# A change to a kernel

A Trainium2 kernel in raw Bass. Each change is traced through the code before it is run; then its result is given, and at the end why.

## The inputs

From the reference program:

~~~python
D_MODEL = 1024
BATCH = 1
SEQ = 256
DEPTH = 2
GRID_W = 64
CTX_LEN = 256
N_MIXERS = 2
N_A_LAYERS = (DEPTH + 1) // 2
N_B_LAYERS = DEPTH // 2
D_FF = 2816
N_MOD = 9
EPS = 1e-6
ROPE_BASE = 10000.0
Q_BLOCK = 128
NEG_INF = -1e30
A_HEADS = 8
A_HEAD_DIM = 64
A_V_DIM = 2 * A_HEAD_DIM
A_QKV_COLS = 3 * A_HEADS * A_V_DIM
A_WIDTH = A_HEADS * A_V_DIM
B_Q_HEADS = 16
B_KV_HEADS = 4
B_HEAD_DIM = 64
B_GROUP = B_Q_HEADS // B_KV_HEADS
B_QKV_COLS = (B_Q_HEADS + 2 * B_KV_HEADS) * B_HEAD_DIM
B_WIDTH = B_Q_HEADS * B_HEAD_DIM
WINDOW = 128
BAND_BLOCK = 128
N_BRANCH = 4
A_HEADS_2 = 4
A_HEAD_DIM_2 = 128
A_WIDTH_2 = A_HEADS_2 * A_HEAD_DIM_2
IDX_HEADS = 4
IDX_DIM = 64
TOPK_MAX = 256
CB_WIDTH = 512
CB_CONV = 31
CC_WIDTH = 512
CC_CONV = 3
SB_HEADS = 4
SB_HEAD_DIM = 128
SB_WIDTH = SB_HEADS * SB_HEAD_DIM
FFN_CONV = 3
ROPE_THETA = 500000.0
ROT_FRACTION_DIV = 4
BLOCK_Q = 128
NORM_EPS = 1e-6
N_IN = sum(SPLIT_SIZES)
_drawn_inputs = setup_inputs
def setup_inputs(seed=0):
    out = dict(first_inputs(seed))
    for name, value in second_inputs(seed + 1).items():
        if name != "x":
            out[name + "_2"] = value
    return out
def setup_inputs(seed=0):
    import zlib
    import numpy as np
    out = dict(_drawn_inputs(seed))
    spreads = {}
    factors = {'b_q_gain': 6.836,
     'b_k_gain': 6.495,
     'b_sink': 8.0,
     'g_qa_2': 7.305,
     'g_ka_2': 6.951,
     'g_kidx_2': 3.006,
     'cb_conv_b_2': 2.858,
     'cb_ln_b_2': 5.791}
    for name, (base, spread) in spreads.items():
        noise = np.random.default_rng([zlib.crc32(name.encode()), seed]).standard_normal(out[name].shape)
        drawn = base * np.exp(spread * noise) if base else spread * noise
        out[name] = __import__('jax').numpy.asarray(drawn.astype(out[name].dtype))
    for name, factor in factors.items():
        out[name] = (out[name] * factor).astype(out[name].dtype)
    return out
~~~

## The kernel

This version passes the check below. Parts that the changes do not touch are left out, as marked.

~~~python
import math
from collections import Counter
import numpy as np
import concourse.bass as bass
from concourse import mybir
from concourse.alu_op_type import AluOpType as ALU
F32 = mybir.dt.float32
F32R = mybir.dt.float32r
I32 = mybir.dt.int32
ACT = mybir.ActivationFunctionType
AX = mybir.AxisListType.X
P = 128
D = 1024
KC = D // P
SEQ = 256
CTX = 256
BOTH = SEQ + CTX
DEPTH = 2
D_FF = 2816
PARTS = (slice(0, SEQ), slice(SEQ, BOTH))
FC = D_FF // P
HALF = FC // 2
# ... lines 23 to 42 left out
RING = 3
RAWS = 4
SLOT = KC * 2 * P
# ... lines 46 to 86 left out
    half = HD // 4
# ... lines 88 to 91 left out
    for to, of, n in axial_swaps():
# ... lines 93 to 136 left out
        half = rot // 2
# ... lines 138 to 146 left out
    def __init__(self, name, n, kc, cols, src, by, dmas=1, first=0):
        self.name, self.n, self.kc, self.cols, self.src, self.by = name, n, kc, cols, src, by
        self.dmas, self.first = dmas, first
class Unit:
    def __init__(self, run, j):
        self.run, self.j, self.at = run, j, run.first + j
        self.t0 = run.t0 + j
        self.slot = self.t0 % RING
        self.low = self.t0 % RAWS
        self.count = self.t0 + 1
        self.out = run.f0 + j + 1
def build(nc, x_t, vecs, consts, positions, cond_rows, ada_first, ada_t, pre_wi, pre_wo, post_wi, post_wo, a_w_qkv, a_w_o, b_w_qkv, b_w_o,
# ... lines 159 to 169 left out
    unit_done, hi_ready, lo_ready = (nc.alloc_semaphore(n) for n in ("unit_done", "hi_ready", "lo_ready"))
    stages, counts = [], {}
    units, psum_users, program, ada_units, chunks = [], [], [], [], []
    turns, turns_landed = {}, [0, 0]
    class Stage:
        def __init__(self, kind, run=None, N=SEQ, h=None, name=None, l=None, gate=None, gain=None, waits=(), x=None, ready=None,
                     after=None, mod=None, layer=None, which=None, wi=None, wo=None, dim=None, dest=None, ch0=0, rot=None, cos=None,
                     sin=None, tiles=None, items=(), scale=None, v=None, out=None, per=None,
                     pair=None, i=None, filler=None, steps=(), conv=None, next=None, early=0, runs=(), beside=(), late=(), pos=0, ahead=None):
            self.late, self.behind, self.angles, self.taps = late, None, None, None
            self.pos, self.select, self.centre, self.late_from = pos, None, None, None
            self.tail = stages[-1] if stages and stages[-1].kind == "heads" else None
            self.opens = stages[-1] if stages and stages[-1].kind == "norm" else None
            self.deferred, self.raw, self.again = None, False, None
            self.leads = None
            self.beside, self.ahead, self.follows, self.begun = beside, ahead, None, 0
            self.kind, self.run, self.N, self.h, self.name, self.l, self.x = kind, run, N, h, name, l, x
            self.gate, self.gain, self.waits, self.ready, self.after, self.mod = gate, gain, waits, ready, after, mod
            self.layer, self.which, self.wi, self.wo, self.pair = layer, which, wi, wo, pair
            self.dim, self.dest, self.ch0, self.rot, self.cos, self.sin = dim, dest, ch0, rot, cos, sin
# ... lines 190 to 195 stand in the diff
            for name, n in events.items():
                counts[name] = counts.get(name, 0) + n
            return self
    def add(run, filler=()):
        run.t0 = len(units)
        units.extend((run, j) for j in range(run.n))
        run.free = "psum_read_" + run.by
        run.f0 = counts.get(run.free, 0)
        psum_users.extend((run.free, run.f0 + j + 1) for j in range(run.n))
        counts[run.free] = run.f0 + run.n
        for j in range(run.n):
            program.extend(("chunk", a.first + k) for a, k in share_of(filler, j, run.n))
# ... lines 208 to 212 left out
    def ada(which):
        run = Run("ada", len(which) * PER_MOD, ADA_K, ADA_COLS, ada_src, None)
        run.t0 = 0
        ada_units.extend((run, j) for j in range(run.n))
        s = Stage("ada", layer=0, which=which, run=run)
# ... lines 218 to 231 left out
        return s.takes(ada_done=run.n, ada_rows=2 * len(which), ada_turned=len(which), mods_summed=len(which),
                       mods_ready=sum(w in (1, 2, 4, 7, 8) for w in which))
    def mods(layer, which):
        s = Stage("mods", layer=layer, which=which)
        s.first = len(chunks)
        s.steps = [(w, c) for w in which for c in range(KC)]
        chunks.extend((layer, w * KC + c) for w, c in s.steps)
        return s.takes(dot_done=2 * len(s.steps), mods_kept=len(which), mods_ready=sum(w in (1, 2, 4, 7, 8) for w in which))
# ... lines 240 to 244 left out
    def statistics(N, after):
        s = Stage("statistics", N=N, after=after)
        s.parts = PARTS if after is not None and N == BOTH else (slice(0, N),)
        per = 0 if after is None else after.run.cols // P
        sums = KC + 2 * per * (len(s.parts) - 1)
        return s.takes(squares_ready=sums, square_added=sums, square_summed=len(s.parts), log_ready=len(s.parts),
                       rstd_ready=len(s.parts), lat_done=len(s.parts) - 1 and 2, lat_kept=len(s.parts) - 1 and 2)
    def norm(N, after, mod=None, gain=None, before="ffn_in", raw=False):
# ... lines 253 to 256 left out
        s.takes(h_lo=n, h_hi_act=n)
# ... lines 258 to 270 left out
    def ffn(N, wi, wo, gate, fills=((), (), (), ())):
        for half in range(2):
            filler = [mods(layer, which) for layer, which in fills[2 * half]]
            wi_run = add(Run("wi", HALF, KC, 2 * P, two_of(wi, half * HALF * P, wi, D_FF + half * HALF * P), "dve", 2), filler)
            first = Stage("ffn_in", N=N, run=wi_run, h=norms[-1], filler=filler).takes(silu_ready=HALF, act_hi=HALF, act_lo=HALF)
# ... lines 276 to 279 left out
    def head_units(run, N, dim, dest, ch0, rot, cos, sin, gain, name=None):
# ... lines 281 to 290 left out
        u.takes(head_tables=1 if gain and rot else 0, head_kept=n, head_squares=n if dim else 0, head_sums=n if dim else 0,
                head_log=n if dim else 0, head_rstd=n if dim else 0, head_rotated=n if rot else 0, head_cos=n, head_summed=n, head_done=n)
# ... lines 293 to 295 left out
    def plan_layer0():
        first = statistics(BOTH, None)
        ada(range(0, 2)).first = first
        program.append(("begin", 0))
        norm(BOTH, None, mod=(0, 0))
        x = ffn(BOTH, pre_wi[0], pre_wo[0], (0, 2), fills=([(0, range(2, 4))], [(0, range(4, 5))], [(0, range(5, 8))], []))
        norm(BOTH, x, mod=(0, 1), before="heads")
# ... lines 303 to 309 left out
        s.takes(scores_ready=2 * NI, score_max=NI, neg_max=NI, probs_ready=2 * NI, prob_sums=NI,
                prob2_scaled=NI, attn_ready=NI, attn_turned=NI, turned_copied=NI, out_head=A_HEADS, out_kept=A_HEADS,
                lam_step=4, lam_exp=1, out_squares=A_HEADS, out_sums=A_HEADS, out_log=A_HEADS, out_rstd=A_HEADS, out_full=A_HEADS, out_hi=A_HEADS, out_ready=A_HEADS)
        run = add(Run("dwo", 4, KC, 2 * P, cols_of(a_w_o[0], 0, 2 * P), "dve"))
        x = Stage("proj", run=run, N=BOTH, gate=(0, 5), x="h", ready=("out_ready", s.b["out_ready"]))
        x.begun, s.before = KC - 1, x
        norm(BOTH, x, mod=(0, 2))
        return ffn(BOTH, post_wi[0], post_wo[0], (0, 8),
                   fills=([(0, range(8, 9)), (1, range(0, 1))], [(1, range(1, 2))], [(1, range(2, 5))], []))
    def plan_layer1(x):
        norm(BOTH, x, mod=(1, 0))
        x = ffn(BOTH, pre_wi[1], pre_wo[1], (1, 2), fills=([(1, range(5, 7))], [], [(1, range(7, 9))], []))
        norm(BOTH, x, mod=(1, 1), before="heads")
# ... lines 323 to 330 left out
        s.takes(s_tables=3, s_scores=n, s_max=n, s_neg=n, s_shift=n, s_probs=2 * n, s_sink=n, s_total=n,
                s_rcp=n, s_attn=2 * n, s_turned=2 * n, s_copied=2 * n, s_chunk=n // 2, s_hi=n // 2, s_out=n // 2)
        run = add(Run("gwo", 4, KC, 2 * P, cols_of(b_w_o[0], 0, 2 * P), "dve"))
        x = Stage("proj", run=run, N=SEQ, gate=(1, 5), x="h", ready=("s_out", s.b["s_out"]))
        norm(SEQ, x, mod=(1, 2))
        first = len(stages)
# ... lines 337 to 340 left out
    def plan_second(l, x):
# ... lines 342 to 348 left out
        g.takes(glu_sig=4, glu_kept=2, conv_pad=1, conv_first=2 * CB_TAPS, conv_steps=CB_TAPS, conv_steps_product=CB_TAPS - 1)
# ... lines 350 to 353 left out
        c.takes(cc_gate=4, cc_pad=1, cc_steps=CC_TAPS, cc_steps_product=CC_TAPS - 1, cc_full=4, cc_hi=4, cc_out=4)
# ... lines 355 to 367 left out
        sel.takes(iw_turned=1, iw_kept=1, idx_scores=nt, idx_relu=2 * nt, idx_sum=nt * HEADS2, top_steps=nt * 22, sel_mask=nt)
# ... lines 369 to 372 left out
        def gates_of(i, first=0, n=4):
            return add(Run("gate", n, KC, 2 * P, cols_of(w, OFF["gate"] + i * D + first * 2 * P, 2 * P), "act", first=first))
        def branch_of(i, wo, first=0, n=4):
# ... lines 376 to 386 left out
        a.takes(s_scores=HEADS2, s_masked=HEADS2, s_neg=HEADS2, s_probs=nt * HEADS2, s_rcp=HEADS2, s_attn=nt * HEADS2,
                s_turned=HEADS2, s_copied=HEADS2, s_chunk=HEADS2, s_hi=HEADS2, s_out=HEADS2)
# ... lines 389 to 396 left out
        oc = Stage("branch", run=whole_branch_of(w_oc), x="oc", pos=1, l=l, late=(oc_gates, od_gates),
                   waits=[("cc_out", c.b["cc_out"] + 4), (od_gates.run.free, od_gates.run.f0 + 2)]).takes(merged=4, late_gates=4, gated_half=2)
        ob_gates = Stage("gates", run=gates_of(1), i=1, pos=3, l=l, h=h, waits=[(oc.run.free, oc.run.f0 + 2)])
        od = Stage("branch", run=whole_branch_of(w_od), x="od", pos=2, l=l, waits=[("od_out", t.b["od_out"] + HEADS2)]).takes(merged=4, gated_half=2)
# ... lines 401 to 403 left out
        n.takes(ln_sum=1, ln_mean=1, ln_mid=4, ln_sq=4, ln_var=1, ln_log=1, ln_rstd=1, ln_out=4, ln_act=4, ln_hi=4, ob_out=4)
# ... lines 405 to 407 left out
        for st, per, at_most in ((g, 2, 4), (c, 2, 12), (q_heads, 1, 2), (v, 1, 2), (a, 1, 4), (ob_gates, 4, CB_TAPS)):
# ... lines 409 to 413 left out
        run = add(Run("merge", 4, KC, 2 * P, cols_of(w_merge[l], 0, 2 * P), "dve"))
        x = Stage("proj", run=run, N=SEQ, x="h", ready=("m_lo", m.b["m_lo"]))
        norm(SEQ, x, gain=f"g_ffn{l}", before="conv_in", raw=True)
        for half in range(2):
            wi_run = add(Run("wi", HALF, KC, 2 * P, two_of(w_gate[l], half * HALF * P, w_up[l], half * HALF * P), "dve", 2))
            f = Stage("conv_in", run=wi_run, l=l, i=half, h=norms[-1], x="raw")
            f.takes(cin_pad=1, gated=HALF, tap0=HALF, tap1=HALF, tap2=HALF, silu_ready=HALF, act_hi=HALF, act_lo=HALF)
            wo_run = add(Run("wd", KC, HALF, P, cols_of(w_down[l], 0, P, half * HALF, HALF), "dve"))
            x = Stage("proj", run=wo_run, N=SEQ, x="act", ready=("act_lo", f.b["act_lo"]))
# ... lines 423 to 428 left out
    def place(name, shape, where=None, dt=F32):
        n = 1
        for d in shape:
            n *= d
        if where is None:
            where = at[0]
            at[0] += (n * 4 + 63) // 64 * 64
        t = nc.alloc_sbuf_tensor_at(name, [P, n], dt, offset=where)
        return t[:, :] if len(shape) == 1 else t[:, :].rearrange("p (a n) -> p a n", a=shape[0])
    raw = [place(f"raw{i}", (SLOT,)) for i in range(RAWS)]
    w_lo = [place(f"w_lo{i}", (SLOT,), base + i * SLOT * 4, F32R) for i in range(RAWS)]
    w_hi = [place(f"w_hi{i}", (SLOT,), dt=F32R) for i in range(RING)]
    chunk_at = at[0]
    chunk_w = [place(f"chunk_w{i}", (D,)) for i in range(2)]
# ... lines 443 to 449 stand in the diff
    stats = place("stats", (64,))
    pos_i = place("pos_i", (1, SEQ), chunk_at, I32)
    rot_gain = place("rot_gain", (2, P))
    ident_r = place("ident_r", (P,), chunk_at + SEQ * 4, F32R)
    band_r = place("band_r", (2 * SEQ,), chunk_at + SEQ * 4 + P * 4, F32R)
    arena = at[0]
# ... lines 456 to 462 stand in the diff
    branch = {n: tuple(over(f"{n}_{half}", 16 + 8 * i + 4 * k, (4, SEQ), F32R) for k, half in enumerate(("hi", "lo")))
              for i, n in enumerate(("oa", "ob", "oc", "od"))}
    turned_qk, turned_gk = place("turned_qk", (4, SEQ), chunk_at), over("turned_gk", 20, (4, SEQ))
    cb_in, cb_sum = place("cb_in", (4, SEQ + CB_TAPS - 1), chunk_at), over("cb_sum", 28, (4, SEQ))
    cc_b, cc_sum = over("cc_b", 32, (4, SEQ)), over("cc_sum", 36, (4, SEQ))
    cb_product, cc_product = over("cb_product", 36, (4, SEQ)), place("cc_product", (4, SEQ), chunk_at + 5 * 1024)
    cc_in = over("cc_in", 40, (4, SEQ + CC_TAPS - 1))
    iq, ik, iw_sb = over("iq", 44.25, (2, SEQ)), over("ik", 46.25, (1, SEQ)), over("iw_sb", 47.25, (2, HEADS2))
    iw_rows = over("iw_rows", 24, (SEQ,))
    spare = [place(f"spare{i}", (KC, BOTH), h_at + i * KC * BOTH * 4)[:, :, SEQ:BOTH] for i in range(2)]
    sqk, aq, ak = spare[0], spare[1][:, 0:4, :], spare[1][:, 4:8, :]
    merged = spare[1]
    raw_hi, raw_lo = h_hi[:, :, SEQ:BOTH], h_lo[:, :, SEQ:BOTH]
# ... lines 476 to 478 left out
    def tmp(name, at_kb, shape, dt=F32):
        return place(name, shape, temp + int(at_kb * 1024), dt)
# ... lines 481 to 503 left out
    ps = [nc.alloc_psum_tensor(f"ps{i}", [P, 2, 512], F32) for i in range(RING)]
# ... lines 505 to 523 left out
    S = {name: nc.alloc_semaphore(name) for name in counts}
    pos_landed = nc.alloc_semaphore("pos_landed")
    turn_landed = [nc.alloc_semaphore(f"turn_landed{i}") for i in range(2)]
    x_landed, vec_landed, early_landed, con_landed, out_stored, cond_cleared, cond_ready, cond_landed, cond_all_ready = (
        nc.alloc_semaphore(n) for n in ("x_landed", "vec_landed", "early_landed", "con_landed", "out_stored", "cond_cleared",
# ... lines 529 to 531 left out
    for kind, n in program:
# ... lines 533 to 543 left out
    for i, (kind, n) in enumerate(whole_loads):
        per_slot[i % RAWS] += 16 * (units[n] if kind == "unit" else ada_units[n])[0].dmas
# ... lines 546 to 549 left out
    def raw_of(kind, n):
        i = n if kind == "ada" else len(ada_units) + n
        return raw[i % RAWS], landed_sem[i % RAWS], landed[i]
    def next_split(u):
        return Unit(*split_unit(u.t0 + 2)) if u.t0 + 2 < len(units) else None
    def split_unit(t):
        run, j = units[t]
        return run, j
    BUF = dict(qk=qk, gq=gq, gk=gk, aq=aq, ak=ak, iq=iq, ik=ik)
    VALUES = dict(v=v_lat, gv=gv)
    XS_VALUES = dict(av=0, sv=4)
    def values_of(name, k, cols):
        if name in VALUES:
            return VALUES[name][:, k, cols]
        at_col = SEQ + cols.start % SEQ
# ... lines 565 to 570 stand in the diff
        two, nm = 2 * ((s.b["head_done"] + i) % 2), s.run.cols // P
        return (turned_qk if s.dest == "qk" else turned_gk)[:, two:two + nm, :]
    def oa_of(chunk):
        return tuple(t[:, chunk, 0:SEQ] for t in branch["oa"])
    def waits_of(eng, s):
        for name, count in s.waits:
            eng.wait_ge(S[name], count)
    block = nc.Block()
    with block:
        @block.sync
        def _(sp):
            def turn(t):
                s, j, _ = turns[t]
                g = s.b["head_done"] + j
                two, nm = 2 * (g % 2), s.run.cols // P
# ... lines 586 to 589 left out
                for to, of, n in axial_swaps():
                    sp.dma_start(o[to:to + n], kept[of:of + n, two:two + nm, 0:SEQ]).then_inc(turn_landed[g % 2], 16)
            sp.dma_start(vec_sb, vecs[:, :]).then_inc(vec_landed, 16)
            sp.dma_start(con_sb[:, 0:EARLY_CON], consts[:, 0:EARLY_CON]).then_inc(early_landed, 16)
            sp.dma_start(xs, x_t.rearrange("(c p) n -> p c n", p=P)).then_inc(x_landed, 16)
            for kind, n in loads:
                if kind == "chunk":
                    layer, at_f = chunks[n]
                    if n >= 2:
                        sp.wait_ge(S["dot_done"], 2 * n - 2)
                    sp.dma_start(chunk_w[n % 2], ada_t[layer][at_f * P:(at_f + 1) * P, :]).then_inc(chunk_landed[n % 2], 16)
                    continue
                if kind == "unit" and n >= RAWS:
                    sp.wait_ge(unit_done, n - RAWS + 1)
# ... lines 604 to 607 left out
                if (kind, n) == ("unit", positions_at):
                    sp.wait_ge(S["dot_done"], 2 * len(chunks))
# ... lines 610 to 615 left out
                for c0, src in run.src(j):
                    sp.dma_start(dst[:, :, c0:c0 + src.shape[2]], src).then_inc(landing, 16)
                if (kind, n) == ("unit", 2):
# ... lines 619 to 621 left out
            sp.dma_start(out.rearrange("(c p) n -> p c n", p=P), xs[:, :, 0:SEQ]).then_inc(out_stored, 16)
            sp.wait_ge(out_stored, 16)
        @block.tensor
        def _(pe):
            def open_unit(u, half=None):
                pe.wait_ge(lo_ready if half is None else half, u.count)
                if u.t0 >= RING:
                    free, count = psum_users[u.t0 - RING]
                    pe.wait_ge(S[free], count)
            def weights(buf, u, k, m0, width):
                at_k = k * u.run.cols + m0
                return buf[:, at_k:at_k + width]
            def products(u, x, tok, k, m, o=None):
                o = ps[u.slot][:, m, tok] if o is None else o
                hi = weights(w_hi[u.slot], u, k, m * P, P)
                x_hi, x_lo = x
# ... lines 638 to 643 stand in the diff
                    open_unit(u)
                first = ready is not None and u.j == 0
                blocks = range(run.cols // P)
                for k, m in [(k, m) for k in range(begun, run.kc) for m in blocks] if first else [(k, m) for m in blocks for k in range(run.kc)]:
                    if first and m == 0:
                        pe.wait_ge(S[ready[0]], ready[1] + k + 1)
                    last = products(u, x, slice(0, N), k, m)
                last.then_inc(unit_done, 1)
            def part(u, x, tok, ready=None, between=None):
                blocks = range(u.run.cols // P)
                for k in range(u.run.kc):
                    if ready is not None:
                        pe.wait_ge(S[ready[0]], ready[1] + k + 1)
                    for m in blocks:
                        last = products(u, x, tok, k, m)
# ... lines 659 to 661 left out
            def rounded_first(u, x, tok, between=None):
                blocks = range(u.run.cols // P)
                open_unit(u, hi_ready)
                for k in range(KC):
                    for m in blocks:
                        o, hi = ps[u.slot][:, m, tok], weights(w_hi[u.slot], u, k, m * P, P)
# ... lines 668 to 677 left out
            def square_sums(st, p):
                tok = st.parts[p]
                per = 0 if st.after is None else st.after.run.cols // P
                pe.wait_ge(S["square_added"], st.b["square_added"] + KC + 2 * per * p)
# ... lines 682 to 684 left out
            def first_opening(u, v, x, name, count):
                blocks, (lat, ctx) = range(u.run.cols // P), PARTS
                def by_hi(w, k):
                    for m in blocks:
                        o, hi = ps[w.slot][:, m, lat], weights(w_hi[w.slot], w, k, m * P, P)
# ... lines 690 to 709 left out
                for k in range(KC):
                    pe.wait_ge(S[name], count + KC + k + 1)
                    for w in (u, v):
                        for m in blocks:
                            last = products(w, x, ctx, k, m)
                        if k == KC - 1:
                            last.then_inc(unit_done, 1)
            def opening(s, x):
# ... lines 718 to 723 left out
                if s.N == BOTH:
# ... lines 725 to 728 left out
                    part(u, x, PARTS[1], (name, count + KC)).then_inc(unit_done, 1)
                    part(v, x, PARTS[1]).then_inc(unit_done, 1)
                    return
                if norm.deferred is not None:
                    open_unit(u)
                    part(u, x, PARTS[0], (name, count)).then_inc(unit_done, 1)
                    rounded_first(v, x, PARTS[0], (1, norm.st, 1)).then_inc(unit_done, 1)
                    return
                open_unit(u)
                if norm.raw:
                    part(u, x, PARTS[0], (name, count)).then_inc(unit_done, 1)
                    square_sums(norm.st, 0)
                    open_unit(v)
                    part(v, x, PARTS[0]).then_inc(unit_done, 1)
# ... lines 743 to 745 left out
                def with_low(k):
                    pe.wait_ge(S[name], count + k + 1)
                    for w in (u, v):
# ... lines 749 to 751 left out
                        if k == KC - 1:
                            last.then_inc(unit_done, 1)
# ... lines 754 to 763 left out
            def ending(s, x):
# ... lines 765 to 769 left out
                apart(u, x, 1, s.next.st).then_inc(unit_done, 1)
                apart(v, x, 1).then_inc(unit_done, 1)
# ... lines 772 to 778 left out
            def beside(s, n, m):
                st, u = s.beside[n]
                run = u.run
                x_hi, x_lo = x_of(st)
# ... lines 783 to 789 left out
                for k in range(run.kc):
                    hi = weights(w_hi[u.slot], u, k, m * P, P)
                    if chunked:
                        pe.wait_ge(S[st.ready[0]], st.ready[1] + k + 1)
# ... lines 794 to 796 left out
                if m == 1:
                    last.then_inc(unit_done, 1)
# ... lines 799 to 801 left out
            def ada_step(s, k):
                kind, j, bank_i, before = s.steps[k]
# ... lines 804 to 834 left out
            def dense_run(s):
                ready = s.h[:2] if s.again is not None else s.h if s.ready is None else s.ready
                x, start, end = x_of(s), 0, s.run.n
                waits_of(pe, s)
                if s.opens is not None:
                    opening(s, x)
                    start = 2
                if s.again is not None:
                    x, start = (h_hi, h_lo), 3
                    third = Unit(s.run, 2)
                    open_unit(third)
                    part(third, x, PARTS[0], ready).then_inc(unit_done, 1)
                if s.next is not None and len(s.next.parts) == 2:
                    end -= 2
                if s.x == "act" and s.N == SEQ:
# ... lines 850 to 856 stand in the diff
                    keep_awake(8)
                    square_sums(s.next.st, 0)
                    keep_awake(10)
            def shared_last(s, x, ready):
                two, last = (Unit(s.run, 0), Unit(s.run, 1)), s.run.kc - 1
                for u in two:
                    open_unit(u)
# ... lines 864 to 873 stand in the diff
                ready = s.h[0], s.h[1] + (KC if N < s.h[2].N or N == BOTH else 0)
                if s.opens is not None:
                    opening(s, (h_hi, h_lo))
                for j in range(run.n):
                    if s.opens is None or j >= 2:
                        dense(Unit(run, j), N, (h_hi, h_lo), ready)
                    if j:
                        head_products(s, j - 1)
                    elif s.tail:
                        head_products(s.tail, s.tail.run.n - 1)
            def head_products(s, i):
                run, N, b = s.run, s.N, s.b
                nm = run.cols // P
                two = 2 * ((b["head_done"] + i) % 2)
                if s.dim:
# ... lines 889 to 893 left out
                    ones = con("blocks" if s.dim == HD else "ones")
# ... lines 895 to 906 left out
            def values(s):
                run = s.run
                for j in range(run.n):
# ... lines 910 to 916 left out
                    for i in range(s.tiles):
# ... lines 918 to 922 left out
                        for k in range(KC):
                            hi, lo = weights(w_hi[u.slot], u, k, 0, run.cols), weights(w_lo[u.low], u, k, 0, run.cols)
# ... lines 925 to 934 left out
                    last.then_inc(unit_done, 1)
# ... lines 936 to 948 left out
            def diff(s):
# ... lines 950 to 986 left out
                u, ready = Unit(s.before.run, 0), s.before.ready
                open_unit(u)
                pe.wait_ge(S["probs_ready"], b["probs_ready"] + 2 * NI)
                for k in range(s.before.begun):
                    pe.wait_ge(S[ready[0]], ready[1] + k + 1)
# ... lines 992 to 1085 left out
            def iw(s):
# ... lines 1087 to 1089 left out
                for k in range(KC):
                    hi, lo = weights(w_hi[u.slot], u, k, 0, HEADS2), weights(w_lo[u.low], u, k, 0, HEADS2)
# ... lines 1092 to 1094 left out
                last.then_inc(unit_done, 1)
# ... lines 1096 to 1188 left out
            def branch_out(s):
                def weigh(u):
                    x, k4 = x_of(s), range(u.run.kc)
                    first = s.ready is not None and u.j == 0
                    open_unit(u)
                    order = [(k, m) for k in k4 for m in (0, 2)] + [(k, m) for m in (1, 3) for k in k4]
                    for k, m in order if first else [(k, m) for m in range(4) for k in k4]:
                        if first and m == 0:
                            pe.wait_ge(S[s.ready[0]], s.ready[1] + k + 1)
                        last = products(u, x, PARTS[0], k, m, ps[u.slot][:, m // 2, m % 2 * SEQ:(m % 2 + 1) * SEQ])
                    last.then_inc(unit_done, 1)
# ... lines 1200 to 1208 left out
        def _(act):
# ... lines 1210 to 1214 left out
            def split(u):
# ... lines 1216 to 1220 left out
                if u.t0 >= RING:
                    act.wait_ge(unit_done, u.count - RING)
                nc.scalar.copy(w_hi[u.slot][:, 0:n], whole[:, 0:n]).then_inc(hi_ready, 1)
# ... lines 1224 to 1227 left out
            def gate_out(s, u, products, function):
                act.wait_ge(unit_done, u.count)
# ... lines 1230 to 1246 left out
            def squares(st, chunks, tok, name, count):
                b = st.b["square_added"]
                for c in chunks:
# ... lines 1250 to 1252 left out
                    nc.scalar.activation(sq[:, c % 4, tok], xs[:, c, tok], ACT.Square, scale=D ** -0.5).then_inc(S["squares_ready"], 1)
            def raw_highs(s, chunks, name, count):
                act.wait_ge(S[name], count)
                for c in chunks:
                    nc.scalar.activation(raw_hi[:, c, :], xs[:, c, 0:SEQ], ACT.Identity, scale=vec(s.gain, c)).then_inc(S["h_hi_act"], 1)
# ... lines 1258 to 1261 left out
            def statistics(s):
# ... lines 1263 to 1267 left out
                for c in range(KC):
                    if c >= 4:
                        act.wait_ge(S["square_added"], b + c - 3)
                    nc.scalar.activation(sq[:, c % 4, :], xs[:, c, :], ACT.Square, scale=D ** -0.5).then_inc(S["squares_ready"], 1)
# ... lines 1272 to 1278 left out
            def rounded(s, p, c):
# ... lines 1280 to 1282 left out
                if s.mod is None:
                    nc.scalar.copy(h_hi[:, c, tok], src).then_inc(S["h_hi_act"], 1)
                    return
                layer, which = s.mod
                nc.scalar.activation(h_hi[:, c, tok], src, ACT.Identity,
                                     bias=mod_sb[layer][:, 3 * which * KC + c, p:p + 1]).then_inc(S["h_hi_act"], 1)
# ... lines 1289 to 1303 left out
            def proj(s):
# ... lines 1305 to 1308 left out
                st, per = norm.st, run.cols // P
                two = len(norm.parts) == 2
# ... lines 1311 to 1349 left out
            def ffn_in(s):
                N, b, run = s.N, s.b, s.run
                def silu(u):
# ... lines 1353 to 1355 left out
                    act.wait_ge(unit_done, u.count)
                    if u.j >= RING:
                        act.wait_ge(S["act_lo"], u.j + (b["act_lo"] + 1 - RING))
# ... lines 1359 to 1363 left out
            def heads(s):
# ... lines 1365 to 1368 left out
                for j in range(run.n):
                    u = Unit(run, j)
                    split_ahead(u)
                    act.wait_ge(unit_done, u.count)
# ... lines 1373 to 1375 left out
                    two = slice(2 * (g % 2), 2 * (g % 2) + nm)
                    nc.scalar.copy(kept[:, two, 0:N], ps[u.slot][:, 0:nm, 0:N]).then_inc(S["head_kept"], 1)
# ... lines 1378 to 1399 left out
            def values(s):
                run = s.run
                for j in range(run.n):
# ... lines 1403 to 1413 left out
                    act.wait_ge(unit_done, u.count)
# ... lines 1415 to 1479 left out
            def soft(s):
# ... lines 1481 to 1493 left out
                def gate(n):
# ... lines 1495 to 1531 left out
            def iw(s):
                u = Unit(s.run, 0)
                split_ahead(u)
                act.wait_ge(unit_done, u.count)
                nc.scalar.copy(iw_rows[0:HEADS2, :], ps[u.slot][0:HEADS2, 0, 0:SEQ]).then_inc(S[s.run.free], 1)
# ... lines 1537 to 1544 left out
            def glu(s):
# ... lines 1546 to 1550 left out
                def gate(u):
                    split_ahead(u)
                    act.wait_ge(unit_done, u.count)
                    if u.j >= RING:
                        act.wait_ge(S["glu_kept"], b["glu_kept"] + u.j - RING + 1)
                    nc.scalar.activation(sil[:, u.j % RING, 0:SEQ], ps[u.slot][:, 1, 0:SEQ], ACT.Sigmoid).then_inc(S["glu_sig"], 1)
# ... lines 1557 to 1567 left out
            def cc(s):
                b = s.b
                def first(u):
                    split_ahead(u)
                    act.wait_ge(unit_done, u.count)
# ... lines 1573 to 1577 left out
                    nc.scalar.copy(sil[:, u.j % RING, 0:SEQ], ps[u.slot][:, 0, 0:SEQ]).then_inc(S["cc_gate"], 1)
                def outer(u):
                    split_ahead(u)
                    act.wait_ge(unit_done, u.count)
                    nc.scalar.copy(cc_b[:, 2 * u.j:2 * u.j + 2, :], ps[u.slot][:, :, 0:SEQ]).then_inc(S[s.run.free], 1)
                sweep(act, s.pair, first)
                sweep(act, s.run, outer)
            def plain(s):
# ... lines 1586 to 1588 left out
                for j in range(s.run.n):
                    u = Unit(s.run, j)
                    split_ahead(u)
                    act.wait_ge(unit_done, u.count)
                    nc.scalar.copy(sqk[:, 2 * u.j:2 * u.j + 2, :], ps[u.slot][:, :, 0:SEQ]).then_inc(S[s.run.free], 1)
                    if j < 2:
                        index_relu(sel, j)
            def stick(s):
# ... lines 1597 to 1620 left out
                def gate(n):
# ... lines 1622 to 1686 left out
            def merged_hi(s, j):
                for c in (2 * j, 2 * j + 1):
                    act.wait_ge(S["merged"], s.ready[1] + j + 1)
                    nc.scalar.copy(h_hi[:, c, 0:SEQ], merged[:, c, :]).then_inc(S["m_hi"], 1)
# ... lines 1691 to 1706 left out
            def conv_in(s):
                b, run = s.b, s.run
                def keep(u):
# ... lines 1710 to 1715 left out
                    if u.j >= RING:
                        act.wait_ge(S["act_lo"], u.j + (b["act_lo"] + 1 - RING))
# ... lines 1718 to 1732 left out
        def _(dve):
# ... lines 1734 to 1755 left out
            def add_whole_branch(s, u):
                b, run = s.b, s.run
                dve.wait_ge(unit_done, u.count)
                for half in range(2):
                    two = slice(4 * u.j + 2 * half, 4 * u.j + 2 * half + 2)
# ... lines 1761 to 1769 left out
                    nc.vector.tensor_tensor(merged[:, two, :], merged[:, two, :], gated_t, ALU.add).then_inc(S["merged"], 1)
                    dve.wait_ge(S["merged"], b["merged"] + 2 * u.j + half + 1)
            def add_branch(s, u, products):
                b, run = s.b, s.run
                dve.wait_ge(unit_done, u.count)
                two = slice(2 * u.at, 2 * u.at + 2)
                o = merged[:, two, :] if s.pos == 0 else gated_t
                gate = gates_sb[:, s.pos % 2 * KC + 2 * u.at:s.pos % 2 * KC + 2 * u.at + 2, :]
                nc.vector.tensor_tensor(o, gate, products, ALU.mult).then_inc(S[run.free], 1)
# ... lines 1779 to 1781 left out
                else:
                    nc.vector.tensor_tensor(merged[:, two, :], merged[:, two, :], gated_t, ALU.add).then_inc(S["merged"], 1)
                    dve.wait_ge(S["merged"], b["merged"] + u.j + 1)
            def halves(o, src, hi_signal, lo_signal, count):
                hi, lo = o
                nc.vector.tensor_copy(hi, src).then_inc(S[hi_signal], 1)
                dve.wait_ge(S[hi_signal], count)
                nc.vector.tensor_tensor(lo, src, hi.bitcast(F32), ALU.subtract).then_inc(S[lo_signal], 1)
# ... lines 1790 to 1806 left out
            def dots(s, k):
                which, c = s.steps[k]
# ... lines 1809 to 1813 left out
                for st in range(2):
                    if n:
                        dve.wait_ge(S["dot_done"], 2 * n + st - 1)
                    nc.vector.scalar_tensor_tensor(dot_t[st], chunk_w[n % 2], 1.0, cond_all[:, st, :], ALU.mult, ALU.mult,
                                                         accum_out=mod_sb[s.layer][:, at_f, st:st + 1]).then_inc(S["dot_done"], 1)
# ... lines 1819 to 1844 left out
            def scale(s, p, c):
                tok, at_c = s.parts[p], p * KC + c
                if c >= RING:
                    dve.wait_ge(S["h_lo"], s.b["h_lo"] + at_c - RING + 1)
# ... lines 1849 to 1858 left out
            def remainder(s, p, c):
                tok, at_c = s.parts[p], p * KC + c
                dve.wait_ge(S["h_hi_act"], s.b["h_hi_act"] + at_c + 1)
                src, hi = full[:, c % RING, tok], h_hi[:, c, tok].bitcast(F32)
                if s.mod is None:
                    ins = nc.vector.tensor_tensor(h_lo[:, c, tok], src, hi, ALU.subtract)
                else:
                    shift = mod_sb[s.mod[0]][:, 3 * s.mod[1] * KC + c, p:p + 1]
                    ins = nc.vector.scalar_tensor_tensor(h_lo[:, c, tok], src, shift, hi, ALU.add, ALU.subtract)
                ins.then_inc(S["h_lo"], 1)
# ... lines 1869 to 1876 left out
                            scale(s, p, c)
                        if c >= 2:
                            remainder(s, p, c - 2)
                    if p == 0:
                        split(Unit(*units[0]))
                        split(Unit(*units[1]))
            def proj(s):
                run, norm = s.run, s.next
                per = run.cols // P
                if s.gate is not None:
# ... lines 1887 to 1893 stand in the diff
                    layer, which = s.gate
                    for m in range(per):
                        c = u.j * per + m
                        for tok in toks:
                            st = tok.start // SEQ
                            o = ps[u.slot][:, m, tok] if len(toks) == s.N // SEQ else ps[u.slot][:, st, m * SEQ:(m + 1) * SEQ]
                            last = nc.vector.scalar_tensor_tensor(xs[:, c, tok], o,
                                                                  mod_sb[layer][:, which * KC + c, st:st + 1], xs[:, c, tok],
                                                                  ALU.mult, ALU.add)
                    return last
                def whole(u):
                    dve.wait_ge(unit_done, u.count)
                    add_on(u, PARTS[:s.N // SEQ]).then_inc(S[run.free], 1)
                def earlier(j):
                    if norm is not None and j:
                        add_squares(norm.st, range((j - 1) * per, j * per), slice(0, s.N), (j - 1) * per)
                        if norm.raw:
                            raw_lows(j - 1)
                def raw_lows(j):
                    for c in range(j * per, (j + 1) * per):
                        dve.wait_ge(S["h_hi_act"], norm.b["h_hi_act"] + c + 1)
                        nc.vector.scalar_tensor_tensor(raw_lo[:, c, :], xs[:, c, 0:SEQ], vec(norm.gain, c), raw_hi[:, c, :].bitcast(F32),
                                                       ALU.mult, ALU.subtract).then_inc(S["h_lo"], 1)
                two = norm is not None and len(norm.parts) == 2
# ... lines 1918 to 1957 left out
                for c in range(KC + 2):
# ... lines 1959 to 1962 left out
                    if c == turn_u:
                        dve.wait_ge(unit_done, u.count)
                        add_on(u, ctx).then_inc(S[run.free], 1)
                    if c == turn_last:
                        dve.wait_ge(unit_done, last.count)
# ... lines 1968 to 1980 left out
            def ffn_in(s):
                N, b, run = s.N, s.b, s.run
                def gated(u):
                    split_ahead(u)
                    if s.filler and u.j == 0:
                        dve.wait_ge(S["h_lo"], s.h[1] + KC * len(s.h[2].parts))
# ... lines 1987 to 1989 left out
                    nc.vector.tensor_tensor(sil[:, r, 0:N], sil[:, r, 0:N], ps[u.slot][:, 1, 0:N], ALU.mult).then_inc(S[run.free], 1)
                    dve.wait_ge(S[run.free], u.out)
                    nc.vector.tensor_copy(act_hi[:, bass.ds(u.j, 1), 0:N].rearrange("p c n -> p (c n)"),
                                          sil[:, r, 0:N]).then_inc(S["act_hi"], 1)
                    if s.angles is not None:
                        if u.j == 0:
                            dve.wait_ge(S["h_lo"], s.h[1] + KC * len(s.h[2].parts))
                        angle_steps(u.j)
                sweep(dve, run, gated)
            def heads(s):
# ... lines 2000 to 2006 left out
                for i in range(run.n):
# ... lines 2008 to 2013 left out
                    two = 2 * ((b["head_done"] + i) % 2)
# ... lines 2015 to 2041 left out
            def turned(s, i):
                run, N, b = s.run, s.N, s.b
                nm, u = run.cols // P, Unit(run, i)
                two = 2 * ((b["head_done"] + i) % 2)
# ... lines 2046 to 2074 left out
            def diff(s):
# ... lines 2076 to 2102 left out
                def head_out(i):
                    h, step = divmod(i - 10, 4)
                    if step == 0 and 0 <= h < A_HEADS:
# ... lines 2106 to 2109 left out
                        nc.vector.tensor_copy(h_hi[:, h, :], qk[:, h, :]).then_inc(S["out_hi"], 1)
# ... lines 2111 to 2331 left out
            def glu(s):
                run, again = s.run, s.again
                def scaled_out(u):
                    dve.wait_ge(unit_done, u.count)
# ... lines 2336 to 2369 left out
            def conv_taps(s, i):
                    if s.taps is None:
                        return
                    conv, first, share, end = s.taps
# ... lines 2374 to 2487 left out
            def conv_in(s):
# ... lines 2489 to 2493 left out
                def taps(u):
# ... lines 2495 to 2499 left out
                    dve.wait_ge(unit_done, u.count)
# ... lines 2501 to 2520 left out
                    nc.vector.tensor_copy(act_hi[:, bass.ds(u.j, 1), 0:SEQ].rearrange("p c n -> p (c n)"),
                                          sil[:, r, 0:SEQ]).then_inc(S["act_hi"], 1)
# ... lines 2523 to 2531 left out
        def _(pool):
            def rest(o, whole, hi, signal):
                nc.gpsimd.tensor_tensor(o, whole, hi.bitcast(F32), ALU.subtract).then_inc(S[signal], 1)
            def act_lows(s):
                N, b = s.N, s.b
                def lows(u):
                    pool.wait_ge(S["act_hi"], u.j + (b["act_hi"] + 1))
                    o, hi = (t[:, bass.ds(u.j, 1), 0:N].rearrange("p c n -> p (c n)") for t in (act_lo, act_hi))
# ... lines 2540 to 2570 left out
            def cc(s):
# ... lines 2572 to 2577 left out
                for c in range(4):
                    pool.wait_ge(S["cc_steps"], b["cc_steps"] + CC_TAPS)
                    hi, lo = (t[:, c, :] for t in branch["oc"])
                    nc.gpsimd.tensor_tensor(cc_sum[:, c, :], cc_sum[:, c, :], cc_b[:, c, :], ALU.mult).then_inc(S["cc_full"], 1)
                    pool.wait_ge(S["cc_full"], b["cc_full"] + c + 1)
                    nc.gpsimd.tensor_copy(hi, cc_sum[:, c, :]).then_inc(S["cc_hi"], 1)
                    pool.wait_ge(S["cc_hi"], b["cc_hi"] + c + 1)
                    rest(lo, cc_sum[:, c, :], hi, "cc_out")
            def layernorm(s):
                for c in range(4):
                    pool.wait_ge(S["ln_hi"], s.b["ln_hi"] + c + 1)
                    hi, lo = (t[:, c, :] for t in branch["ob"])
# ... lines 2590 to 2662 left out
~~~

## The check

Each version is built for the chip and then run in the instruction-level simulator with its race detector on. The run must end, and the outputs must be finite and agree with the reference within bounds. A version can fail by a data race, a semaphore race, a deadlock, NaN or inf, wrong values, a read of memory that it has not written, or a refusal by the build. The simulator fills memory that was never written with NaN and refuses most reads of bytes that still belong to an earlier tile.

## Change 1, to the kernel above

~~~diff
--- before.py
+++ after.py
@@ -190,6 +190,8 @@
             self.tiles, self.items, self.scale, self.v, self.i = tiles, items, scale, v, i
             self.out, self.per, self.filler, self.runs, self.steps, self.conv, self.next, self.early = out, per, filler, runs, steps, conv, next, early
             self.b = Counter(counts)
+            if kind == "proj" and N == SEQ:
+                self.takes(half_added=run.n - 1)
             if kind != "mods":
                 stages.append(self)
         def takes(self, **events):
@@ -443,7 +445,8 @@
     cond_all = place("cond_all", (2, D))
     xs = place("xs", (KC, BOTH))
     h_at = at[0]
-    h_hi, h_lo = place("h_hi", (KC, BOTH), dt=F32R), place("h_lo", (KC, BOTH), dt=F32R)
+    h_both = place("h_both", (2 * KC, BOTH), dt=F32R)
+    h_hi, h_lo = h_both[:, 0:KC, :], h_both[:, KC:2 * KC, :]
     vec_sb, con_sb = place("vec_sb", (N_VEC,)), place("con_sb", (N_CON,))
     mod_sb = [place(f"mod_sb{i}", (MODC, 2)) for i in range(DEPTH)]
     cond = place("cond", (KC, 32))
@@ -456,7 +459,8 @@
     ARENA = 48 * 1024
     def over(name, at_kb, shape, dt=F32):
         return place(name, shape, arena + int(at_kb * 1024), dt)
-    act_hi, act_lo = over("act_hi", 0, (HALF, BOTH), F32R), over("act_lo", 22, (HALF, BOTH), F32R)
+    act_both = over("act_both", 0, (2 * HALF, BOTH), F32R)
+    act_hi, act_lo = act_both[:, 0:HALF, :], act_both[:, HALF:2 * HALF, :]
     qk, v_lat = over("qk", 0, (2 * KC, BOTH)), over("v_lat", 32, (4, D))
     gq, gk, gv = over("gq", 0, (KC, SEQ)), over("gk", 8, (2, BOTH)), over("gv", 16, (4, B_KV_HEADS * HD))
     gates_sb = over("gates_sb", 0, (2 * KC, SEQ))
@@ -565,6 +569,8 @@
         return xs[:, XS_VALUES[name] + 2 * k + cols.start // SEQ, at_col:at_col + cols.stop - cols.start]
     def x_of(s):
         return dict(h=(h_hi, h_lo), raw=(raw_hi, raw_lo), act=(act_hi, act_lo), **branch)[s.x or "h"]
+    def beside_halves(s, j):
+        return s.kind == "proj" and s.N == SEQ and j < s.run.n - 1
     def dest_of(s, ch):
         return BUF[s.dest][:, s.ch0 + ch, :]
     def turned_of(s, i):
@@ -638,6 +644,27 @@
                 pe.matmul(o, hi, x_hi[:, k, tok], start=k == 0, stop=False)
                 pe.matmul(o, hi, x_lo[:, k, tok], start=False, stop=False)
                 return pe.matmul(o, weights(w_lo[u.low], u, k, m * P, P), x_hi[:, k, tok], start=False, stop=k == u.run.kc - 1)
+            def whole_products(u, s, k, m):
+                n = u.run.kc
+                both, x_hi = (act_both, act_hi) if s.x == "act" else (h_both, h_hi)
+                two = both[:, k:k + both.shape[1] // 2 + 1:both.shape[1] // 2, 0:SEQ]
+                hi, lo = weights(w_hi[u.slot], u, k, m * P, P), weights(w_lo[u.low], u, k, m * P, P)
+                if not k:
+                    pe.matmul(ps[u.slot][:, m, :], hi, two, start=True, stop=False)
+                last = pe.matmul(ps[u.slot][:, m, 0:SEQ], lo, x_hi[:, k, 0:SEQ], start=False, stop=False)
+                if k:
+                    last = pe.matmul(ps[u.slot][:, m, :], hi, two, start=False, stop=k == n - 1)
+                return last
+            def projected(s, u, x, k, m):
+                return whole_products(u, s, k, m) if beside_halves(s, u.j) else products(u, x, PARTS[0], k, m)
+            def projection(s, u, x, ready):
+                open_unit(u)
+                first, blocks = ready is not None and u.j == 0, range(u.run.cols // P)
+                for k, m in [(k, m) for k in range(u.run.kc) for m in blocks] if first else [(k, m) for m in blocks for k in range(u.run.kc)]:
+                    if first and m == 0:
+                        pe.wait_ge(S[ready[0]], ready[1] + k + 1)
+                    last = projected(s, u, x, k, m)
+                last.then_inc(unit_done, 1)
             def dense(u, N, x, ready=None, begun=0):
                 run = u.run
                 if not begun:
@@ -850,7 +877,10 @@
                     shared_last(s, x, ready)
                     start = 2
                 for j in range(start, end):
-                    dense(Unit(s.run, j), s.N, x, ready, s.begun if not j else 0)
+                    if s.kind == "proj" and s.N == SEQ:
+                        projection(s, Unit(s.run, j), x, ready)
+                    else:
+                        dense(Unit(s.run, j), s.N, x, ready, s.begun if not j else 0)
                 if end < s.run.n:
                     ending(s, x)
                 elif s.next is not None and not s.next.raw:
@@ -864,10 +894,10 @@
                     for k in range(last):
                         if u.j == 0:
                             pe.wait_ge(S[ready[0]], ready[1] + k + 1)
-                        products(u, x, PARTS[0], k, 0)
+                        projected(s, u, x, k, 0)
                 pe.wait_ge(S[ready[0]], ready[1] + last + 1)
                 for u in two:
-                    products(u, x, PARTS[0], last, 0).then_inc(unit_done, 1)
+                    projected(s, u, x, last, 0).then_inc(unit_done, 1)
             def heads(s):
                 run, N = s.run, s.N
                 pe.wait_ge(con_landed, 16)
@@ -1887,7 +1917,26 @@
                     if s.b["mods_kept"]:
                         dve.wait_ge(S["mods_kept"], s.b["mods_kept"] - sum(len(a.which) for a in s.filler or ()))
                     dve.wait_ge(S["mods_ready"], s.b["mods_ready"] - sum(w in (1, 2, 4, 7, 8) for a in s.filler or () for w in a.which))
+                def add_halves(u):
+                    chunks = slice(u.j * per, (u.j + 1) * per)
+                    for half, tok in enumerate(PARTS):
+                        if half:
+                            dve.wait_ge(S["half_added"], s.b["half_added"] + u.j + 1)
+                        if s.gate is None:
+                            last = nc.vector.tensor_tensor(xs[:, chunks, 0:SEQ], ps[u.slot][:, 0:per, tok], xs[:, chunks, 0:SEQ], ALU.add)
+                        else:
+                            layer, which = s.gate
+                            for m in range(per):
+                                c = u.j * per + m
+                                last = nc.vector.scalar_tensor_tensor(xs[:, c, 0:SEQ], ps[u.slot][:, m, tok],
+                                                                      mod_sb[layer][:, which * KC + c, 0:1], xs[:, c, 0:SEQ],
+                                                                      ALU.mult, ALU.add)
+                        if not half:
+                            last.then_inc(S["half_added"], 1)
+                    return last
                 def add_on(u, toks):
+                    if beside_halves(s, u.j):
+                        return add_halves(u)
                     if s.gate is None:
                         xc = xs[:, u.j * per:(u.j + 1) * per, 0:SEQ]
                         return nc.vector.tensor_tensor(xc, ps[u.slot][:, 0:per, 0:SEQ], xc, ALU.add)
~~~

### Trace

1. The hunks in order.
 - `Stage.__init__`: a proj stage with N == SEQ takes `half_added` = run.n - 1.
 - `h_both` (16, 512) F32R replaces two tensors; `h_hi` and `h_lo` become slices.
 - `act_both` (22, 512) at arena 0 likewise.
 - `beside_halves(s, j)`: true for a SEQ proj except on its last unit.
 - PE: `whole_products`, `projected`, `projection`. They touch `ps[slot][:, m, 0:512]`, `w_hi`, `w_lo`, `unit_done`.
 - `dense_run` sends SEQ proj units to `projection`.
 - `shared_last` calls `projected`.
 - DVE: `add_halves`, reached from `add_on`; it touches both column halves of a bank, `xs`, `mod_sb` and `half_added`.

2. Layout. One of the old h tensors is 8*512*4 = 16384 bytes, a multiple of 64, so `h_lo` began at `h_at` + 16384. In `h_both`, chunk 8 begins at 8*2048 = 16384, the same byte. `spare` uses `h_at + i * KC * BOTH * 4`, which is unchanged. For act, 11*512*4 = 22528 = 22 KiB, the old offset of `act_lo`; the end is 45056 bytes, below the 48 KiB arena. No address moves and no space is added. The dtype is still F32R, so `bitcast(F32)` and `bass.ds(u.j, 1)` work on slices with the same inner shape.

3. Does the strided slice pick the right two chunks? `both[:, k:k + both.shape[1] // 2 + 1:both.shape[1] // 2, 0:SEQ]`. For h the half is 8: k=0 gives 0:9:8, chunks 0 and 8; k=4 gives 4 and 12; k=7 gives 7:16:8, chunks 7 and 15. For act the half is 11: k=0 gives 0 and 11; k=5 gives 5 and 16; k=10 gives 10:22:11, chunks 10 and 21. Each pair is hi[k], lo[k]. The upper bounds 16 and 22 equal the sizes, so nothing runs outside.

4. Is the matmul legal? The moving operand is [128, 2, 256], which is 512 columns; the partition step stays in dim 0 and later dims step within the row. The Trainium skill's PSUM page limits a matmul's output to one 2 KiB bank, 512 fp32. `ps` is [P, 2, 512], so `ps[slot][:, m, :]` is exactly one bank. Output [128, 512] against moving [128, 2, 256] has equal element counts; the dimension counts differ, and how the builder treats that is not printed. The weights are the same 128-column F32R operands as in `products`.

5. Accumulation, traced for unit 0 of wd, kc = 11. k=0: hi on 512 columns with start=True sets the whole bank afresh; then lo times x_hi is added on columns 0:256, start=False. k=1: lo on 0:256, then hi on all 512. k=10: lo on 0:256, then hi on 512 with stop=True. Columns 0:256 hold hi·hi + lo·hi, columns 256:512 hold hi·lo. Their sum is the three products of `products`. Only one start touches the bank, on its first write, so no partial sum loses its bits, and both halves are written before any read. With m = 0, 1 (merge, gwo) the two groups are in different banks, so the k-outer order of the first unit is safe.

6. Are operands ready? `projection` opens the unit (`lo_ready` and the slot's earlier `psum_users` release), then for j = 0 waits `ready[1] + k + 1` before m = 0 of every k, as `dense` did. For act, `act_lo` is raised after lo is written, and lo is computed from hi. For merge, `m_lo` stands where it stood, and for gwo `s_out`; n//2 = 8 covers k = 0..7. The old `products` read both x_hi[k] and x_lo[k] at that point, so the new reads need nothing earlier. Units j > 0 follow on the same queue after all those waits.

7. Could `begun` be lost? `x.begun` is set to KC - 1 for dwo only, and that stage has `N=BOTH`; it still goes to `dense`. For SEQ, begun is 0, the default. The two-part `ending` needs `len(s.next.parts) == 2`, which `norm` gives only for N == BOTH. So SEQ projs run to n.

8. `shared_last`. Units 0 and 1 are opened, k = 0..9 run through `projected`, then k = 10 with `then_inc(unit_done, 1)` on its result. wd has n = 8, so j = 0, 1 both pass `beside_halves`. `whole_products` returns at k = 10 the 512-column matmul, the last issued; the Trainium skill's TensorE page has matmuls complete in program order, so `unit_done` covers the earlier ones. The loops then start at 2.

9. Do PE and DVE agree on which units are halved? PE: `projected` tests `beside_halves(s, u.j)`. DVE: `add_on` tests the same function. For wd, j = 0..6 are halved and 7 is plain; for merge and gwo, 0..2 halved and 3 plain. The plain unit uses `products` on 0:SEQ and the old DVE line. Does PE's `beside` function bypass this for a proj? It takes units from `s.beside`, whose construction is left out; the printed candidates are gates and branch stages, whose kinds are not proj.

10. `half_added` counts. `self.b = Counter(counts)` is taken before `takes`, so `s.b["half_added"]` is the sum over earlier SEQ projs. Unit j raises it once and waits for b + j + 1: j=0 waits b+1, j=3 b+4, j=6 b+7, and the stage adds 7 for n = 8. For n = 4: b+1..b+3, adds 3. Only DVE raises it and only DVE waits, the increment preceding the wait in its queue, so no deadlock and no ambiguous count. `S` is built from `counts`, so the name exists.

11. Is the second half's read of `xs` ordered? The first pass ends with `last.then_inc(S["half_added"], 1)`, and the wait follows. For gwo with gate and per = 2, the increment sits on m = 1 only, while the second pass begins with m = 0. Can m = 0's write be unfinished? The Trainium skill's PSUM page calls the VectorE queue strict FIFO, and its VectorE page says the next op does not start until the pipe empties, while warning that this alone is not a read-after-write fence. Here a whole instruction and a wait on its completion stand between, and the VectorE page lists either the semaphore or an intervening op as removing the stale read. That closes it.

12. Do outside readers see half-added `xs`? `whole` attaches `.then_inc(S[run.free], 1)` to the returned `last`, the final second-half op. `raw_lows` waits for `h_hi_act`, which ACT raises after a wait handed in by its left-out caller. If that caller waits on `run.free`, as its role suggests, it sees both halves. PSUM release also uses `run.free`, after columns 256:512 are read. Unit t+3 cannot overwrite earlier.

13. DVE operands: one PSUM input, one SBUF input, [P,1] scalar from `mod_sb[..., 0:1]`; output F32 in SBUF. `PARTS` gives 0:256 and 256:512, the two halves written. Shapes for the ungated case are [P, per, 256] on all three. PE writes another slot's banks meanwhile, so there is no bank overlap within a slot.

14. Weighing. Layout, counts, accumulation and ordering all close in the printed lines. The riskiest access is the second-half add into `xs`, closed by `dve.wait_ge(S["half_added"], s.b["half_added"] + u.j + 1)`. What remains is the builder's view of a 3-D moving operand against a 2-D output, and unprinted users of these banks or stages. The forecast is a pass.

Verdict before the run: it passes the check (chance of passing: 83 in 100).

### Result

The version passed the check. It also gave the right result on a Trainium2 chip.

## Why change 1 passed

A near version read memory that it had not written, or went out of bounds:

~~~text
RuntimeError: Attempt to read data for sbuf tensor h_both_66 (id: 23) accessed memory that's potentially conflicting with
  - h_hi_64 (line 438, 
~~~

From that version to this one:

~~~diff
--- before.py
+++ after.py
@@ -446,6 +446,6 @@
     xs = place("xs", (KC, BOTH))
     h_at = at[0]
-    h_hi, h_lo = place("h_hi", (KC, BOTH), dt=F32R), place("h_lo", (KC, BOTH), dt=F32R)
-    h_both = place("h_both", (2 * KC, BOTH), h_at, F32R)
+    h_both = place("h_both", (2 * KC, BOTH), dt=F32R)
+    h_hi, h_lo = h_both[:, 0:KC, :], h_both[:, KC:2 * KC, :]
     vec_sb, con_sb = place("vec_sb", (N_VEC,)), place("con_sb", (N_CON,))
     mod_sb = [place(f"mod_sb{i}", (MODC, 2)) for i in range(DEPTH)]
@@ -460,6 +460,6 @@
     def over(name, at_kb, shape, dt=F32):
         return place(name, shape, arena + int(at_kb * 1024), dt)
-    act_hi, act_lo = over("act_hi", 0, (HALF, BOTH), F32R), over("act_lo", 22, (HALF, BOTH), F32R)
     act_both = over("act_both", 0, (2 * HALF, BOTH), F32R)
+    act_hi, act_lo = act_both[:, 0:HALF, :], act_both[:, HALF:2 * HALF, :]
     qk, v_lat = over("qk", 0, (2 * KC, BOTH)), over("v_lat", 32, (4, D))
     gq, gk, gv = over("gq", 0, (KC, SEQ)), over("gk", 8, (2, BOTH)), over("gv", 16, (4, B_KV_HEADS * HD))
~~~

The weakest place was the name under which `whole_products` reads its moving operand: `two` is sliced from `both`, which is `h_both` or `act_both`, while other engines write through `h_hi`, `h_lo`, `act_hi` and `act_lo`. What keeps it right is `h_hi, h_lo = h_both[:, 0:KC, :], h_both[:, KC:2 * KC, :]` and the matching `act_both` line: each written half is a view of the tensor that is read.

The near version placed `h_hi`, `h_lo` and `h_both` as separate tensors over the same bytes. Its message names a read of `h_both_66` conflicting with `h_hi_64`. The rule comes from the check and that message: most reads under one tensor of bytes written under another are refused. The differing act lines had the same form, but the shown message does not reach them.

Elsewhere, each bank of a halved unit has one `start=True` on its full 512 columns, so both halves accumulate; `beside_halves` decides on PE and DVE alike, and the wait on `half_added` orders the second addition into `xs`.

The trace in hindsight. The forecast was right. Step 2 came nearest to the deciding lines: it showed that `h_lo` stays at byte 16384 and `act_lo` at 22528, and called the names slices. It argued from addresses, though, and never asked who writes `h_both` under that name; the near version had those same addresses and was refused. Steps 5, 9, 10 and 11 close accumulation, agreement of the two engines, counts and the `xs` order soundly.

Step 4 left open the [128, 2, 256] moving operand against a [128, 512] output; the pass settles that the build accepts it, and the chip run that it computes rightly. Step 9 rested on left-out lines for `s.beside`, and step 12 on a left-out caller of `raw_highs`; no fault showed at either.

To carry over. When a change reads two buffers as one wider operand, check that the writers' names are views of the very tensor read, since this simulator refuses most reads through one allocation of bytes that still belong to another at the same addresses.
